# A change to a kernel

A Trainium2 kernel in Tile. Each change is traced through the code before it is run; then its result is given, and at the end why.

## The inputs

From the reference program:

~~~python
D_MODEL = 1024
BATCH = 1
SEQ = 512
DEPTH = 1
CHUNK = 64
N_META = 16
PAD_FRONT = CHUNK - N_META
SSD_EXPAND = 2
SSD_INNER = SSD_EXPAND * D_MODEL
SSD_HEAD_DIM = 64
SSD_HEADS = SSD_INNER // SSD_HEAD_DIM
SSD_GROUPS = 8
SSD_HPG = SSD_HEADS // SSD_GROUPS
SSD_STATE = 128
SSD_CONV = 4
SSD_GN = SSD_GROUPS * SSD_STATE
SSD_XBC = SSD_INNER + 2 * SSD_GN
POOL_WIDTH = D_MODEL
POOL_WINDOWS = (2, 4, 8, 16)
POOL_GROUPS = len(POOL_WINDOWS)
POOL_GROUP_DIM = POOL_WIDTH // POOL_GROUPS
N_BRANCH = 2
COL_Z = 0
COL_XBC = COL_Z + SSD_INNER
COL_DT = COL_XBC + SSD_XBC
COL_POOL = COL_DT + SSD_HEADS
COL_GATE = COL_POOL + POOL_WIDTH
IN_COLS = COL_GATE + N_BRANCH * D_MODEL
N_EXPERTS = 16
N_EXPERT_GROUPS = 4
EXPERTS_PER_GROUP = N_EXPERTS // N_EXPERT_GROUPS
TOP_K = 2
D_EXPERT = 512
DN_ALPHA = (2.0 * DEPTH) ** 0.25
DN_BETA = (8.0 * DEPTH) ** -0.25
LN_EPS = 1e-5
RMS_EPS = 1e-5
kernel_name = "hybrid_ssd_pool_moe_deepnorm"
~~~

The reference program's inputs, by name, type and shape:

~~~text
x: float32 [1, 512, 1024]
meta_tokens: float32 [16, 1024]
ln_in_g: float32 [1024]
ln_in_b: float32 [1024]
w_router: float32 [1024, 16]
w_in: float32 [1, 1024, 9248]
conv_w: float32 [1, 4, 4096]
conv_b: float32 [1, 4096]
dt_bias: float32 [1, 32]
a_log: float32 [1, 32]
d_skip: float32 [1, 32]
ssd_norm_w: float32 [1, 2048]
w_ssd_out: float32 [1, 2048, 1024]
w_pool: float32 [1, 4, 256, 256]
pool_scale: float32 [1, 1024]
b_gate: float32 [1, 2048]
w_out: float32 [1, 1024, 1024]
ln1_g: float32 [1, 1024]
ln1_b: float32 [1, 1024]
w_exp_gate: float32 [1, 16, 1024, 512]
w_exp_up: float32 [1, 16, 1024, 512]
w_exp_down: float32 [1, 16, 512, 1024]
ln2_g: float32 [1, 1024]
ln2_b: float32 [1, 1024]
~~~

## The kernel

This version passes the check below. Parts that the changes do not touch are left out, as marked.

~~~python
import itertools
import math
from contextlib import ExitStack
import concourse.bass as bass
import concourse.tile as tile
from concourse import mybir
from concourse._compat import with_exitstack
from concourse.masks import make_identity
F32 = mybir.dt.float32
F32R = mybir.dt.float32r
BF = mybir.dt.bfloat16
I32 = mybir.dt.int32
U32 = mybir.dt.uint32
AF = mybir.ActivationFunctionType
OP = mybir.AluOpType
AX = mybir.AxisListType
ENG = mybir.EngineType
D = 1024
NM = 16
S = 512
# ... lines 21 to 33 left out
NE = 16
DE = 512
ALPHA = 2.0 ** 0.25
LN_EPS = 1e-5
EPS2 = LN_EPS / ALPHA ** 2
RMS_EPS = 1e-5
NT = S // 128
NX = 10
CAP = 96
# ... lines 43 to 68 left out
SG = 1
EV = (0, 3, 2)
NPRE = 4
FAR = 65536
SEED = float(0x5F3759DF) - 2.0 ** 22 - 2.0 ** 31
class InOrder:
    def __init__(self, tc, eng):
        self.tc, self.eng = tc, eng
    def __getattr__(self, name):
        f = getattr(self.eng, name)
        return lambda *a, **k: self.tc.keep_in_program_order(f(*a, **k))
@with_exitstack
def hybrid_kernel(ctx, tc, x, meta_tokens, ln_in_g, ln_in_b, w_router, w_in, conv_w, conv_b,
# ... lines 82 to 84 left out
    V, A, G, T, Q = nc.vector, nc.scalar, nc.gpsimd, nc.tensor, nc.sync
# ... lines 86 to 90 left out
    def bcast_row(v, n):
        return bass.AP(tensor=v.tensor, offset=v.offset, ap=[[0, 128], [1, n]])
    consts = ctx.enter_context(tc.tile_pool(name="consts", bufs=1))
    dram = ctx.enter_context(tc.tile_pool(name="dram", bufs=1, space=bass.MemoryType.DRAM))
    rawp = ctx.enter_context(tc.tile_pool(name="raw", bufs=RP))
    ga = ctx.enter_context(tc.tile_pool(name="ga", bufs=1))
# ... lines 97 to 100 left out
    h1_dram = dram.tile([S, D], F32, name="h1_dram")
    s_dram = dram.tile([4, 128, 2, S], F32, name="s_dram")
    o_dram = dram.tile([S, D], F32, name="o_dram")
# ... lines 104 to 107 left out
    G.affine_select(out=mask, in_=mask, pattern=[[1, 128]], compare_op=OP.is_ge, fill=0.0,
                    base=0, channel_multiplier=-1)
# ... lines 110 to 114 left out
    G.affine_select(out=tri, in_=onesb, pattern=[[1, 128]], compare_op=OP.is_ge, fill=0.0,
                    base=-1, channel_multiplier=-1)
    exact = dict(allow_small_or_imprecise_dtypes=True)
    iota_r = consts.tile([128, 128], F32, name="iota_r")
    G.iota(iota_r, pattern=[[1, 128]], base=0, channel_multiplier=0, **exact)
    tokc = consts.tile([128, NT], F32, name="tokc")
    G.iota(tokc, pattern=[[128, NT]], base=-FAR, channel_multiplier=1, **exact)
    tokf = consts.tile([128, NT], F32, name="tokf")
    G.iota(tokf, pattern=[[128, NT]], base=0, channel_multiplier=1, **exact)
    rev4 = consts.tile([128, 4], F32, name="rev4")
    G.iota(rev4, pattern=[[-1, 4]], base=4, channel_multiplier=0, **exact)
    ohs = consts.tile([128, NT, NE], BF, name="ohs")
# ... lines 127 to 131 left out
    jc, epsc, epsq, ixl = (few[:, i:i + 1] for i in range(4))
# ... lines 133 to 139 left out
    wsl = consts.tile([128, NE], F32, name="wsl")
    ixq = [consts.tile([128, NE], I32, name=f"ixq{i}") for i in range(2)]
    wq = [consts.tile([128, NE], F32, name=f"wq{i}") for i in range(2)]
    rest = consts.tile([128, NT], I32, name="rest")
# ... lines 144 to 154 left out
    def rsqrt_steps(r, u, hv, src, scale, eps):
        yield V.tensor_scalar(hv, src, 0.5 * scale, 0.5 * eps, op0=OP.mult, op1=OP.add)
        yield V.tensor_scalar(r.bitcast(I32), hv.bitcast(I32), -0.5, SEED, op0=OP.mult, op1=OP.add)
        for _ in range(3):
            if r.shape[1] == 1:
                yield V.tensor_scalar(u, r, r, hv, op0=OP.mult, op1=OP.mult)
            else:
                yield V.tensor_mul(u, r, r)
                yield V.tensor_mul(u, u, hv)
            if r.shape[1] == 1:
                yield V.tensor_scalar(r, u, -1.5, r, op0=OP.add, op1=OP.mult)
            else:
                yield V.scalar_tensor_tensor(r, u, -1.5, r, op0=OP.add, op1=OP.mult)
    def run(steps):
        for _ in steps:
            pass
    def weave(*steps):
        steps = list(steps)
        while steps:
            steps = [s_ for s_ in steps if next(s_, None) is not None]
    def ln_stats(pool, v, rows=128, e=LN_EPS):
        st = pool.tile([128, 2, 6], F32, name="st", tag="st", bufs=2)
# ... lines 177 to 179 left out
    def ln_scale(pool, st, rows=128, e=LN_EPS, between=None):
        mv = pool.tile([128, 8], F32, name="mv", tag="mv", bufs=2)
        mean, var, r, u, nb, hv = (mv[:rows, i:i + 1] for i in range(6))
# ... lines 183 to 189 left out
    wsp = ctx.enter_context(tc.tile_pool(name="wsp", bufs=3, side="right"))
# ... lines 191 to 203 left out
    def split(src, n=1, E=None, copies=None):
# ... lines 205 to 207 left out
    def split_to(wh, wl, src, n=1, E=None, copies=None):
# ... lines 209 to 220 left out
    def gather(dst, src, ix):
        n = ix.shape[0]
        return G.indirect_dma_start(out=dst[:n], out_offset=None, in_=src, in_offset=off(ix), **lim(src))
    with ExitStack() as p1:
# ... lines 225 to 246 left out
            t = rawp.tile([128, KT, n], F32, name="raw", tag="raw")
# ... lines 248 to 285 left out
        st, yst, yend = {}, {}, {}
# ... lines 287 to 297 left out
            r = rawp.tile([128, KT, 256], F32, name="raw", tag="raw")
# ... lines 299 to 322 left out
        hd = hd_s.enter_context(tc.tile_pool(name="head", bufs=1, side="right"))
# ... lines 324 to 339 left out
        def rows(v, r0, n):
# ... lines 341 to 354 left out
        last_ = {}
        def evac_h(dst, src, k, n):
# ... lines 357 to 363 left out
            E = G if k % 4 < EV[1] else V
# ... lines 365 to 370 left out
        def stats(v, n, o):
            s_ = hd.tile([128, 2, 6], F32, name="st", tag="st", bufs=3)
            for h in range(2):
                V.bn_stats(s_[:n, h, :], v[:n, h * 512:(h + 1) * 512])
            V.bn_aggr(o[:n], s_[:n])
        def chain(i, scale):
            yield from rsqrt_steps(rq[i][:, 0], rq[i][:, 1], rq[i][:, 2], ab[i][:, :, 1], scale, LN_EPS)
        def norm(v, n, i, c):
            V.tensor_scalar(v[:n], v[:n], ab[i][:n, c, 0:1], rq[i][:n, 0, c:c + 1],
                            op0=OP.subtract, op1=OP.mult)
        plain = V, A, G
        V, A, G = (InOrder(tc, e_) for e_ in plain)
        wdr = rawp.tile([128, KT, 4, HEADS], F32, name="raw", tag="raw")
# ... lines 384 to 395 left out
        for t in (2, 3):
            a_ = ab[1][:, t - 2, :]
            nm = sums_[:, t - 2:t - 1]
# ... lines 399 to 424 left out
        for t in (2, 3):
            nm, r, nb = sums_[:, t - 2:t - 1], rq[1][:, 0, t - 2:t - 1], rq[1][:, 3, t - 2:t - 1]
# ... lines 427 to 438 left out
        V, A, G = plain
# ... lines 440 to 449 left out
        for ins in last_.values():
# ... lines 451 to 462 left out
        V.tensor_scalar(du, de, 1.0, None, op0=OP.add)
# ... lines 464 to 466 left out
        V.tensor_scalar(dq, dd, 0.0, None, op0=OP.is_equal)
# ... lines 468 to 472 left out
        V.scalar_tensor_tensor(dv, dv, 0.0, du, op0=OP.max, op1=OP.add)
# ... lines 474 to 476 left out
        V.tensor_scalar(de, dv, acol, None, op0=OP.mult)
# ... lines 478 to 482 left out
        for c0, n in chunks:
            A.activation(dq[:, c0:c0 + n], du[:, c0:c0 + n], AF.Exp, scale=-1.0,
                         bias=du[:, c0 + n - 1:c0 + n])
# ... lines 486 to 517 left out
        def g_pool(gi):
            MARK(f"pool{gi}")
            r = load_win(COL_POOL + gi * 256, 256) if gi else None
            rp = rawp.tile([128, 2, 256], F32, name="raw", tag="raw")
# ... lines 522 to 543 left out
            ze = ga.tile([128, 4, S], F32, name="ze")
            sg = [ze[:, j, :] for j in range(2)]
# ... lines 546 to 558 left out
        for ins in last_.values():
# ... lines 560 to 564 left out
        wr = rawp.tile([128, 3, KT, NE], F32, name="raw", tag="raw")
# ... lines 566 to 582 left out
        def ssd_a(g):
# ... lines 584 to 589 left out
            ze = ga.tile([128, 4, S], F32, name="ze")
# ... lines 591 to 620 left out
            XP = ga.tile([128, 2, NT, 256], F32, name="XP")
# ... lines 622 to 652 left out
            st[g].append((M, ze, X, prev))
        def ssd_b(g):
            MARK(f"ssdb{g}")
            xs, Bt, Ct, (M, ze, X, prev) = st.pop(g)
            zs, ea = ze[:, :2, :], ze[:, 2:, :]
            ys = []
            for j in range(2):
                dg = ss()
                of = ss()
                for c in range(NT):
                    T.matmul(of[:, c * 128:(c + 1) * 128], lhsT=prev[:, c, j * 128:(j + 1) * 128],
# ... lines 664 to 670 left out
                V.tensor_mul(y, of, ea[:, j, :])
                V.scalar_tensor_tensor(y, xs[j][:, NM:], col(C_DS + 2 * g + j), y,
                                       op0=OP.mult, op1=OP.add)
                V.tensor_add(y, y, dg)
                V.tensor_mul(y, y, zs[:, j, :])
                ys.append(y)
# ... lines 677 to 679 left out
            for j in range(2):
                A.activation(sq[j], ys[j], AF.Square)
                nw = col(C_NW + 2 * g + j)
                ends = [A.activation(yH[:, j, :], ys[j], AF.Copy, scale=nw).ins,
                        V.scalar_tensor_tensor(yL[:, j, :], ys[j], nw, yH[:, j, :],
                                               op0=OP.mult, op1=OP.subtract).ins]
            ends.append(V.tensor_add(sq[0], sq[0], sq[1]).ins)
# ... lines 687 to 693 left out
            run(rsqrt_steps(r, u, ve, pr[:, :NT], 1.0 / 256, RMS_EPS))
            yst[g] = (yH, yL, r)
        def g_out(g, wgt=None, ts=range(NT), ps2=()):
            MARK(f"out{g}")
            yH, yL, rstd = yst[g]
            wh, wl = wgt or out_w(g)
            for t, hf in [(t, hf) for t in ts for hf in range(2)]:
# ... lines 701 to 710 left out
                if (t, hf) in POOLED.get(g, ()):
                    f = pre[npre[0] % NPRE][:, :512]
                    npre[0] += 1
                    A.activation(f, ps, AF.Copy, scale=rstd[:, t:t + 1])
# ... lines 715 to 717 left out
                else:
                    last_[V] = V.scalar_tensor_tensor(a, ps, rstd[:, t:t + 1], a, op0=OP.mult, op1=OP.add).ins
        def out_w(g):
            r = rawp.tile([128, 2, D], F32, name="raw", tag="raw")
            Q.dma_start(r, w_ssd_out[0, g * 256:(g + 1) * 256, :].rearrange("(j p) c -> p j c", p=128))
# ... lines 723 to 725 left out
        for q in range(4):
            sg = gate_pair(q)
            gate(COL_GATE + q * 256, C_BG + 2 * q, [sg[:, j, :] for j in range(2)])
            Q.dma_start(s_dram[q], sg)
# ... lines 730 to 746 left out
        for q in range(4):
            sg = gate_pair(q)
            A.dma_start(sg, s_dram[q])
            sg0.append(sg)
# ... lines 751 to 754 left out
        def wo_half(hf):
            for u in range(2):
                r = rawp.tile([128, 4, 512], F32, name="raw", tag="raw")
                Q.dma_start(r, w_out[0, u * 512:(u + 1) * 512, hf * 512:(hf + 1) * 512]
                            .rearrange("(j p) c -> p j c", p=128))
                if hf:
                    with ExitStack() as late:
                        for ins in yend[GROUPS - 1]:
                            late.enter_context(tc.issue_after(ins))
                        wo[hf].append(wcols(split(r)))
                else:
                    if u:
                        w0 = hpool.tile([128, 4, 512], F32R, name="wo", tag="hL0")
                        w1 = [hpool.tile([128, 2, 512], F32R, name="wo", tag=f"hL{i}") for i in (1, 2)]
                        for i in range(2):
                            c = slice(2 * i, 2 * i + 2)
                            split_to(w0[:, c], w1[i], r[:, c], E=[G])
                        wo[hf].append(wcols([w0]) + [[t[:, k, :] for t in w1 for k in range(2)]])
                    else:
# ... lines 774 to 776 left out
                        wo[hf].append(wcols(w))
        wo_half(0)
        mixT = []
        def mix(t):
            MARK(f"mix{t}")
            c = slice(t * 128, (t + 1) * 128)
            mt = ga.tile([128, 2, KT, 128], F32R, name="mt", tag=("ze", "XP", "yHL", "M")[t])
            mixT.append(mt)
            for i in range(2):
                k4 = slice(4 * i, 4 * i + 4)
# ... lines 787 to 793 left out
                last_[A] = A.copy(mt[:, 0, k4], m).ins
                (G if (t, i) in MS else V).tensor_sub(mt[:, 1, k4], m, mt[:, 0, k4])
        def out_mm(t, hf, stages=None, at=()):
            pso = (ss() if PX == 2 else mm()[:, PX, :]) if (t, hf) == (0, 0) else psC.tile([128, 512], F32, name="pso")
            ops = [(k, w, i) for k in range(KT) for w, i in ((0, 0), (1, 0), (0, 1))]
            for n, (k, w, i) in enumerate(ops):
                for r in [r for m, r in at if m == n]:
                    next(stages[r])
                MARK(f"wo{t}{hf}")
# ... lines 803 to 816 left out
        lnp = p1.enter_context(tc.tile_pool(name="lnp", bufs=2, reuse_waits="tile"))
        vt = [lnp.tile([128, D], F32, name=f"v{t}", bufs=1) for t in range(NT)]
        g1B = lnp.tile([128, D], F32, name="g1B", bufs=1)
        b1B = lnp.tile([128, D], F32, name="b1B", bufs=1)
        rawx = [ctx.enter_context(tc.tile_pool(name=f"rawx{i}", bufs=1, side="right", reuse_waits="tile"))
                for i in range(RX)]
        wg, wu, wd = w_exp_gate[0], w_exp_up[0], w_exp_down[0]
        order = [g * 4 + k for k in range(4) for g in range(4)]
        first = rawx[RX - 1].tile([128, 4, 512], F32, name="raw", tag="raw")
        xT = hpool.tile([128, KT, 128], F32, name="xT", tag="hL1")
        xg1 = hpool.tile([128, D], F32, name="xg1", tag="hL2")
        hb = hpool.tile([128, 2, 2048], F32, name="hb", tag="hH")
        early = [hpool.tile([128, 4, 512], F32, name="rawh", tag="hL0"), hb[:, 0, :].rearrange("p (k c) -> p k c", k=4)]
        with tc.high_priority():
            G_ = InOrder(tc, G)
            for t in range(NT):
                G_.dma_start(vt[t], h_dram[t * 128:(t + 1) * 128, :])
            rows2(G_, first, wu[order[0]], 512)
            G_.dma_start(g1B, bcast_row(ln1_g, D))
            last_[G] = G_.dma_start(b1B, bcast_row(ln1_b, D)).ins
        with tc.issue_after(last_[G]):
            G.memset(xg1[:, 768:], 0.0)
            for i, pat in enumerate(([[32, 2], [0, 2], [1, 32]], [[0, 4], [1, 32]])):
                sel = xg1[:, 512 + 128 * i:640 + 128 * i]
                G.iota(sel, pattern=pat, base=64 * i, channel_multiplier=0, **exact)
                V.tensor_scalar(sel, sel, tokf[:, 0:1], None, op0=OP.is_equal)
        with tc.issue_after(last_[A]):
            A.activation(few[:, 6:7], epsc, AF.Exp)
        wg_ = [early[0], wsp.tile([128, 4, 512], F32, name="raww", tag="wh3", bufs=1)]
        wu_ = [early[1], first]
        for r, src, r0 in ((wg_[1], wg[order[0]], 512), (wg_[0], wg[order[0]], 0), (wu_[0], wu[order[0]], 0)):
            rows2(Q, r, src, r0)
        iw = ss()[:, :2 * NE]
        def small(name, n=1, dt=F32):
            return lnp.tile([128, n], dt, name=name, tag=name, bufs=1)
        sta = [lnp.tile([128, 2, 6], F32, name=f"sta{t}", bufs=1) for t in range(NT)]
        def post(t, hf, pso):
            c = slice(hf * 512, (hf + 1) * 512)
            V.scalar_tensor_tensor(vt[t][:, c], vt[t][:, c], ALPHA, pso, op0=OP.mult, op1=OP.add)
            V.bn_stats(sta[t][:, hf, :], vt[t][:, c])
        def rmax(o, i):
            V.tensor_reduce(out=o, in_=i, op=OP.max, axis=AX.X)
        def router(t):
            MARK(f"router{t}")
            v = vt[t]
            hT = lnp.tile([128, KT, 128], F32, name="hT", bufs=1)
            for i in range(2):
# ... lines 864 to 867 left out
                yield
                MARK(f"router{t}")
# ... lines 870 to 872 left out
            with tc.high_priority(offset=HP1) if t == NT - 1 else ExitStack():
                lg, mn = small("lg", NE), small("mn")
                mean, r, nb = ln_scale(lnp, sta[t], between=lambda mean: V.scalar_tensor_tensor(
                    lg, wsum, mean, pl[:, :NE], op0=OP.mult, op1=OP.subtract))
                V.scalar_tensor_tensor(lg, lg, r, wbias, op0=OP.mult, op1=OP.subtract)
                h1 = v
                V.tensor_reduce(out=mn, in_=lg, op=OP.min, axis=AX.X)
                e8 = small("e8", 32).rearrange("p (g c e) -> p g c e", g=4, c=2)
                ex = A.activation(e8, lg.rearrange("p (g e) -> p g e", g=4)[:, :, None, :].to_broadcast([128, 4, 2, 4]),
                             AF.Exp, scale=-1.0, bias=mn)
                exs.append(ex.ins)
                with tc.issue_after(ex.ins):
                    A.activation(v, v, AF.Identity, bias=nb, scale=r)
                if t < NT - 1:
                    G.dma_start(h1_dram[t * 128:(t + 1) * 128, :], h1)
                else:
                    with tc.issue_after(ex.ins):
                        A.dma_start(h1_dram[t * 128:(t + 1) * 128, :], h1)
                e4 = e8[:, :, 0, :]
                ef = e8.rearrange("p g c e -> p g (c e)")
                pr6 = small("pr6", 24).rearrange("p (g e) -> p g e", g=4)
                V.tensor_add(pr6[:, :, 0:4], ef[:, :, 0:4], ef[:, :, 1:5])
                V.tensor_add(pr6[:, :, 4:6], ef[:, :, 0:2], ef[:, :, 2:4])
                gs, gm, gq, gx = small("gs", 4), small("gm"), small("gq", 4), small("gx")
                rmax(gs, pr6)
                rmax(gm, pr6.rearrange("p g e -> p (g e)"))
                V.scalar_tensor_tensor(gq, gs, gm, rev4, op0=OP.is_equal, op1=OP.mult)
                rmax(gx, gq)
                ms = small("ms", NE)
                V.scalar_tensor_tensor(ms.rearrange("p (g e) -> p g e", g=4),
                                       rev4[:, :, None].to_broadcast([128, 4, 4]), gx, e4,
                                       op0=OP.is_equal, op1=OP.mult)
                m8, i8, fi = small("m8", 8), small("i8", 8, U32), small("fi", 2)
                V.max(out=m8, in_=ms)
                V.max_index(out=i8, in_max=m8, in_values=ms)
                V.tensor_copy(fi, i8[:, 0:2])
                oh = [oha[:, t, k, :] for k in range(2)]
                V.tensor_scalar(oh[0], iota_r[:, :NE], fi[:, 0:1], None, op0=OP.is_equal)
                V.scalar_tensor_tensor(ohs[:, t, :], iota_r[:, :NE], fi[:, 1:2], oh[0],
# ... lines 912 to 919 stand in the diff
            for q in range(t):
                T.matmul(pr[:, :NE], lhsT=onesb, rhs=ohs[:, q, :], start=(q == 0), stop=False)
            T.matmul(pr[:, :NE], lhsT=tri, rhs=ohs[:, t, :], start=(t == 0), stop=True)
            R0 = xg1[:, t * 128:(t + 1) * 128]
            e0 = slice(order[0], order[0] + 1)
            with tc.high_priority():
                r0_ins.append(V.scalar_tensor_tensor(R0, iota_r, pr[:, e0], ohs[:, t, e0].to_broadcast([128, 128]),
                                                     op0=OP.is_equal, op1=OP.mult).ins)
            R0s.append(R0)
            yield
            MARK(f"router{t}")
            with tc.high_priority(offset=HP2) if t >= NT - 2 else ExitStack():
                jk = small("jk", 2 * NE)
                den = small("den")
                V.tensor_add(den, m8[:, 0:1], m8[:, 1:2])
                V.reciprocal(den, den)
                V.tensor_scalar(wts[:, t, :], m8[:, 0:2], den, 1.0 / ALPHA, op0=OP.mult, op1=OP.mult)
                for k in range(2):
                    to = small(f"to{k}", 2 * NE)
                    A.activation(to[:, :NE], oh[k], AF.Copy, scale=tokc[:, t:t + 1])
                    A.activation(to[:, NE:], oh[k], AF.Copy, scale=wts[:, t, k:k + 1])
                    rk = rank[:, t, k:k + 1]
                    V.scalar_tensor_tensor(jk[:, k * NE:(k + 1) * NE], oh[k], 1.0, pr[:, :NE],
                                           op0=OP.mult, op1=OP.mult, accum_out=rk)
                    R = lnp.tile([128, 128], F32, name="R", tag=f"R{k}", bufs=1)
                    V.tensor_scalar(R, iota_r, rk, None, op0=OP.is_equal)
                    T.matmul(iw, lhsT=R, rhs=to, start=(t == 0 and k == 0), stop=(t == NT - 1 and k == 1))
            yield
        def x_out(ps, n):
            for k in range(KT):
                o, p = xT[:, k, :n], ps[k // 4][:, k % 4, :n]
                g, b = (gb1[:, i, k:k + 1] for i in range(2))
                if k < 4:
                    A.activation(o, p, AF.Identity, bias=b, scale=g)
                else:
                    last_[V] = V.tensor_scalar(o, p, g, b, op0=OP.mult, op1=OP.add).ins
        def place(t):
            MARK("place")
            if not xps:
                xps.extend(psC.tile([128, 4, 128], F32, name="pso") for _ in range(2))
            for k in range(KT):
                T.matmul(xps[k // 4][:, k % 4, :CAP], lhsT=cols2(vt[t], k), rhs=R0s[t][:, :CAP],
                         start=(t == 0 and k % 4 == 0), stop=(t == NT - 1 and k % 4 == 3))
        def quad(p, lhs, rhs, m, **kw):
            for j in range(4):
                last_['PE'] = T.matmul(p[BK * j:BK * (j + 1), m], lhsT=lhs(j), rhs=rhs(j), **kw).ins
        def gu(ws, ps=None):
            MARK("gu")
            if ps is None:
                ps = psG.tile([128, 256], F32, name="gu")
            for n in range(KT):
                w, k = ws[n // 4], n % 4
                quad(ps, lambda j: xT[:, n, BK * (j // 2):BK * (j // 2) + BK],
                     lambda j: w[:, k, 256 * (j % 2):256 * (j % 2) + 256], slice(0, 256),
                     start=(n == 0), stop=(n == KT - 1))
            return ps
# ... lines 976 to 980 left out
        T_, T = T, InOrder(tc, T)
        for hf in range(2):
            for t in range(1 - hf, NT):
                post(t, hf, out_mm(t, hf, stages, AT[t] if hf else ()))
        for r in LASTS:
            if isinstance(r, str):
                place(int(r))
            else:
                next(stages[r])
        with tc.high_priority():
            x_out(xps, CAP)
        pg0 = gu(wg_, psC.tile([128, 512], F32, name="pso")[:, :256])
        def to_idx(dst, src):
            return V.tensor_scalar(dst, src, float(FAR), None, op0=OP.add)
        MARK("idx")
        ix_ins = to_idx(idx, iw[:, :NE]).ins
        iws = small("iws", 2 * NE)
        V.tensor_copy(iws, iw)
        A.copy(wsl, iw[:, NE:])
        pq = ss()
        for i in range(2):
            sel = xg1[:, 512 + 128 * i:640 + 128 * i]
            T.matmul(pq[:, 2 * NE * i:2 * NE * (i + 1)], lhsT=sel, rhs=iws, start=True, stop=True)
            V.tensor_scalar(ixq[i], pq[:, 2 * NE * i:2 * NE * i + NE], 2.0 + 2.0 * i, few[:, 4 + i:5 + i],
                            op0=OP.mult, op1=OP.add)
            V.tensor_copy(wq[i], pq[:, 2 * NE * i + NE:2 * NE * (i + 1)])
        g1 = gather(xg1, h1_dram[:, :], idx[:CAP, order[1]:order[1] + 1]).ins
        pn = ss()
        for q in range(NT):
            T.matmul(pn[:, :NE], lhsT=onesb, rhs=ohs[:, q, :], start=(q == 0), stop=(q == NT - 1))
# ... lines 1011 to 1013 left out
        c1 = V.tensor_copy(ctab, cnt[0:1]).ins
        T = T_
        with tc.issue_after(c1), tc.issue_after(g1):
            for t in range(NT):
                V.tensor_mul(vt[t], vt[t], g1B)
                V.tensor_add(vt[t], vt[t], b1B)
                G.dma_start(o_dram[t * 128:(t + 1) * 128, :], vt[t])
    rawz = ctx.enter_context(tc.tile_pool(name="rawz", bufs=RZ, reuse_waits="tile"))
    mo = ctx.enter_context(tc.tile_pool(name="mo", bufs=2, reuse_waits="tile"))
    psG = ctx.enter_context(tc.tile_pool(name="psG", bufs=2, space=bass.MemoryType.PSUM, reuse_waits="tile"))
    psT = ctx.enter_context(tc.tile_pool(name="psT", bufs=3, space=bass.MemoryType.PSUM, reuse_waits="tile"))
# ... lines 1025 to 1029 left out
        return lambda shape, dt: pool.tile(list(shape), dt, name="raw", tag=tag, **kw)
    one, two = dict(bufs=1), dict(bufs=2)
    places = ([tile_of(wsp, "wl3", **one)] + [tile_of(rawp, "raw")] * RP
              + [tile_of(rawx[i], "raw") for i in range(RX - 2, -1, -1)]
              + [hb_(1)] + [tile_of(ga, t) for t in ("ze", "XP", "yHL", "M")]
              + [tile_of(wsp, t, **two) for t in ("wh", "wl")] * 2
              + [tile_of(hpool, "hL0"), tile_of(wsp, "wh3", **one), hb_(0), tile_of(rawx[RX - 1], "raw")]
              + [tile_of(rawz, "raw")] * RZ)
    def slot(shape, dt=F32):
        nu[0] += 1
        return places[(nu[0] - 1) % len(places)](shape, dt)
    def fetch(src, n):
        rs = []
        for u in range(2):
            r = slot((128, n // 128, src.shape[1]))
            if n == 512:
                rows2(Q, r, src, u * n)
            else:
                Q.dma_start(r, src[u * n:(u + 1) * n, :].rearrange("(k p) c -> p k c", p=128))
            rs.append(r)
        return rs
    YS = [mo.tile([128, 768], F32, name=f"ys{i}", bufs=1) for i in range(2)]
    hT = mo.tile([128, 4, 128], F32, name="hT", bufs=1)
    XG = [mo.tile([128, D], F32, name="xg", bufs=1), xg1]
    G.memset(XG[0], 0.0)
    def scatter(dst, src, ix, **kw):
        n = ix.shape[0]
        return G.indirect_dma_start(out=dst, out_offset=off(ix), in_=src[:n], in_offset=None, **lim(dst), **kw)
    def xprep(xg, n=CAP):
        MARK("xprep")
        ps = []
        for i in range(2):
            ps.append(psT.tile([128, 4, 128], F32, name="pt"))
            for k in range(4):
                T.transpose(ps[i][:, k, :n], cols2(xg[:n], 4 * i + k), ident[:n, :n])
        x_out(ps, n)
    gu3 = psG.tile([128, 256], F32, name="gu3", bufs=1)
    py3 = psY.tile([128, 256], F32, name="py3")
    def count(i):
        with tc.issue_after(last_['PE']):
            cnts[i] = nc.values_load(ctab[0:1, order[i]:order[i] + 1], engines=[ENG.PE], min_val=0, max_val=S)
    def third_block(i):
        if not i:
            return ExitStack()
        with ExitStack() as both:
            both.enter_context(tc.issue_after(last_["PE"]))
            both.enter_context(tc.If(cnts[i] > 2 * BK))
            return both.pop_all()
    def gu_third(i, ws):
        with third_block(i):
            for q, w2 in enumerate(ws):
                for n in range(KT):
                    w, k = w2[n // 4], n % 4
                    quad(gu3, lambda j: xT[:, n, 2 * BK:3 * BK], lambda j: w[:, k, 128 * j:128 * j + 128],
                         slice(128 * q, 128 * q + 128), start=(n == 0), stop=(n == KT - 1))
        return gu3
    def gu_all(src):
        ws = fetch(src, 512)
        ps = psG.tile([128, DE], F32, name="gu")
# ... lines 1089 to 1091 left out
    def silu(pg, n=256):
        MARK("act")
        sg = mo.tile([128, DE], F32, name="sg", bufs=SG)
        A.activation(sg[:, :n], pg[:, :n], AF.Silu)
        return sg
    def act(pg, pu, n=256, p3=None, sg=None):
        sg = sg or silu(pg, n)
        V.tensor_mul(sg[:, :n], sg[:, :n], pu[:, :n])
        if p3 is not None:
            A.activation(sg[:, 256:384], p3[:, :128], AF.Silu)
            V.tensor_mul(sg[:, 256:384], sg[:, 256:384], p3[:, 128:])
        return sg
    def htr(h, n=3):
        MARK("htr")
        p = psT.tile([128, 4, 128], F32, name="pt")
        for k in range(n):
            T.transpose(p[:, k, :], h[:, k * 128:(k + 1) * 128], ident)
        if n:
            A.copy(hT[:, :n], p[:, :n])
    def htr_split(h, hhl):
        MARK("htr")
# ... lines 1113 to 1124 left out
    def down(i, ws):
        MARK("down")
        p = psY.tile([128, 512], F32, name="py")
        for n in range(4):
            u, k = n // 2, n % 2
            w = ws[u]
            quad(p, lambda j: hT[:, k, 2 * BK * (j // 2) + BK * u:2 * BK * (j // 2) + BK * u + BK],
                 lambda j: w[:, k, 512 * (j % 2):512 * (j % 2) + 512], slice(0, 512), start=(n == 0), stop=(n == 3))
        with third_block(i):
            for n in range(4):
                w, k = ws[n // 2], n % 2
                quad(py3, lambda j: hT[:, 2, BK * n:BK * n + BK], lambda j: w[:, k, 256 * j:256 * j + 256],
                     slice(0, 256), start=(n == 0), stop=(n == 3))
        return p
    def down_all(src):
        ws = fetch(src, 256)
        p = [psG.tile([128, 512], F32, name="pye", tag="gu") for _ in range(2)]
# ... lines 1142 to 1146 left out
    def down_split(us, hhl):
        MARK("down")
        py = [psG.tile([128, 512], F32, name="pye", tag="gu")[:CAP] for _ in range(2)]
        for u in range(2):
# ... lines 1151 to 1154 left out
            for k, n, hf in ms:
                x_, ww = ((0, wh), (0, wl), (1, wh))[n]
                T.matmul(py[hf], lhsT=hhl[:, x_, 2 * u + k, :], rhs=ww[:, k, hf * 512:(hf + 1) * 512],
                         start=(u == 0 and k == 0 and n == 0), stop=(u == 1 and k == 1 and n == 2))
        return py
    def fl(v):
        return v.rearrange("p a b -> p (a b)")
    def apart(ins, n):
        for o in [o for a in adds[-n:] for o in a]:
            tc.declare_no_dep(ins, o, reason="experts of different groups have no token in common")
        if len(adds) > n:
            for o in adds[-n - 1]:
                tc.add_manual_dep(ins, o.name,
                                  mybir.DependencyInfo(mybir.DependencyClass.Sync, mybir.DependencyReason.DATA),
                                  reason="the last expert of the group")
    def add_rows(p, i):
        ys = YS[i % 2]
        both = []
        for q, (c, n) in enumerate(((slice(0, 512), 2), (slice(512, 768), 4))):
            A.activation(ys[:, c], (p, py3)[q], AF.Copy, scale=col_of(wq[q], i))
            sc = scatter(o_dram[:, :].rearrange("s (h c) -> (s h) c", h=n), ys[:, c], col_of(ixq[q], i),
                         compute_op=OP.add).ins
            apart(sc, 3)
            both.append(sc)
        tc.declare_no_dep(both[1], both[0], reason="different tokens")
        adds.append(both)
        return both
    gb2 = []
    def ln2_cols():
        mv = mo.tile([128, 8], F32, name="mv", tag="mv", bufs=5)
        return [mv[:, i:i + 1] for i in range(8)], mv[:, 0:2]
    def scale_steps(c, st=None, shift=False):
        mean, var, _, r, u, nb, hv, _ = c
        if st is not None:
            yield V.bn_aggr(st[1], st[0])
        yield from rsqrt_steps(r, u, hv, var, 1.0 if st else 1.0 / D, EPS2)
        if shift and st:
            yield V.scalar_tensor_tensor(nb, mean, -1.0, r, op0=OP.mult, op1=OP.mult)
        elif shift:
            yield V.tensor_mul(nb, mean, r)
    def ln2_apply(v, o, mean, r, c=slice(0, D)):
        V.scalar_tensor_tensor(o[:, c], v[:, c], mean, gb2[0][:, c], op0=OP.subtract, op1=OP.mult)
        V.scalar_tensor_tensor(o[:, c], o[:, c], r, gb2[1][:, c], op0=OP.mult, op1=OP.add)
    def gather_o(og, ix, E):
        E.memset(og, 0.0)
        gather(og, o_dram[:, :], ix)
        return og
    def add_part(py, w_, og, on, st, hf):
        c = slice(hf * 512, (hf + 1) * 512)
        V.scalar_tensor_tensor(on[:, hf, :], py[hf], w_, og[:, c], op0=OP.mult, op1=OP.add)
        V.bn_stats(st[:, hf, :], on[:, hf, :])
    def finish_rows(py, w_, ix, og):
        on, st = spare[0], bn_tile()
        for hf in range(2):
            add_part(py, w_, og, on, st, hf)
        scatter(o_dram[:, :], fl(on), ix)
        c, ag = ln2_cols()
        weave(scale_steps(c, (st, ag)))
        ln2_apply(fl(on), og, c[0], c[3])
# ... lines 1214 to 1299 stand in the diff
        efl = ov[:, 88:89 + NX]
        cmpt = ov[0:1, 104:104 + NX * NE].rearrange("p (j e) -> p j e", e=NE)
        V.tensor_scalar(ntx, cnt, float(CAP), None, op0=OP.is_gt)
        for lim in range(CAP + 128, S, 128):
            V.scalar_tensor_tensor(ntx, cnt, float(lim), ntx, op0=OP.is_gt, op1=OP.add)
        V.tensor_tensor_scan(inc, ones[:, :NE], ntx, 0.0, op0=OP.mult, op1=OP.add)
        V.tensor_sub(base, inc, ntx)
        for t in range(NT):
            for k in range(2):
                V.scalar_tensor_tensor(jk2, oha[:, t, k, :], 1.0, base, op0=OP.mult, op1=OP.mult,
                                       accum_out=bk[:, t, k:k + 1])
        V.scalar_tensor_tensor(sx, bk, 128.0, rank, op0=OP.mult, op1=OP.add)
        V.tensor_scalar(sx, sx, 1.0 - CAP, None, op0=OP.add)
        V.scalar_tensor_tensor(sx, rank, float(CAP), sx, op0=OP.is_ge, op1=OP.mult)
        V.tensor_scalar(sx, sx, -1.0, None, op0=OP.add)
        V.tensor_tensor(out=cmpt, in0=inc[0:1, None, :].to_broadcast([1, NX, NE]),
                        in1=iota_r[0:1, 0:NX, None].to_broadcast([1, NX, NE]), op=OP.is_le)
        V.tensor_reduce(out=efl[0:1, 1:1 + NX], in_=cmpt, op=OP.add, axis=AX.X)
        V.tensor_scalar(efl[0:1, 1:1 + NX], efl[0:1, 1:1 + NX], float(NE - 1), None, op0=OP.min)
        V.tensor_copy(efl[0:1, 0:1], inc[0:1, NE - 1:NE])
        V.tensor_copy(etab, efl[0:1, :])
    def col_of(v, i):
        return v[:, order[i]:order[i] + 1]
    def ix_of(i):
        return idx[:CAP, order[i]:order[i] + 1]
    adds = []
    overflow()
    plain = V, A, G, Q, T
    T = InOrder(tc, T)
# ... lines 1329 to 1335 stand in the diff
        pg = gu(wg2) if i else pg0
        if i:
            count(i)
            htr(hs.pop(i - 1))
        pu = gu(wu2)
        hs[i] = act(pg, pu, p3=gu_third(i, (wg2, wu2)))
# ... lines 1342 to 1385 stand in the diff
    nu[0] = after
    with tc.For_i(0, nx, 1) as j:
        ex = nc.values_load(etab[0:1, bass.ds(j + 1, 1)], engines=[ENG.SP], min_val=0, max_val=NE - 1)
        scatter(o_dram[:, :], fl(on), ixl[:CAP])
        V.memset(ixl, FAR)
        sr = mo.tile([128, NT, 2], F32, name="sr", bufs=1)
        V.tensor_scalar(sr, sx, jc, None, op0=OP.subtract)
        V.tensor_scalar(jc, jc, 128.0, None, op0=OP.add)
        pi = psT.tile([128, 512], F32, name="pt")
        for t in range(NT):
            for k in range(2):
                R = fl(spare[0])[:, 128 * k:128 * k + 128]
                V.tensor_scalar(R, iota_r, sr[:, t, k:k + 1], None, op0=OP.is_equal)
                tw = mo.tile([128, 2], F32, name="twx")
                V.tensor_copy(tw[:, 0:1], tokc[:, t:t + 1])
                V.tensor_copy(tw[:, 1:2], wts[:, t, k:k + 1])
                T.matmul(pi[:, 0:2], lhsT=R, rhs=tw, start=(t == 0 and k == 0), stop=(t == NT - 1 and k == 1))
        ixx = mo.tile([128, 1], I32, name="ixx", bufs=1)
        wx = mo.tile([128, 1], F32, name="wx", bufs=1)
        to_idx(ixx, pi[:, 0:1])
        V.tensor_copy(wx, pi[:, 1:2])
        V.memset(XG[0], 0.0)
        gather(XG[0], h1_dram[:, :], ixx)
        ox = gather_o(slot((128, 2, D))[:, 0, :], ixx, V)
        xprep(XG[0], 128)
        e1 = bass.ds(ex, 1)
        hx = act(gu_all(wg[e1].rearrange("o d f -> (o d) f")), gu_all(wu[e1].rearrange("o d f -> (o d) f")), DE)
        htr(hx, 4)
        p = down_all(wd[e1].rearrange("o d f -> (o d) f"))
        finish_rows(p, wx, ixx, ox)
DBG = lambda *a: None
MARK = lambda *a: None
_INS = ["x", "meta_tokens", "ln_in_g", "ln_in_b", "w_router", "w_in", "conv_w", "conv_b", "dt_bias",
        "a_log", "d_skip", "ssd_norm_w", "w_ssd_out", "w_pool", "pool_scale", "b_gate", "w_out",
        "ln1_g", "ln1_b", "w_exp_gate", "w_exp_up", "w_exp_down", "ln2_g", "ln2_b"]
_OUTS = [((1, S, D), "float32")]
def kernel(**inputs):
# ... lines 1423 to 1429 left out
    for name in _INS:
        a = _np.ascontiguousarray(inputs[name])
        arrays[f"in_{name}_dram"] = a
        args.append(nc.dram_tensor(f"in_{name}_dram", a.shape, _mybir.dt.from_np(a.dtype), kind="ExternalInput").ap())
    for i, (shape, dtype) in enumerate(_OUTS):
        dt = _mybir.dt.from_np(_np.dtype(dtype))
        args.append(nc.dram_tensor(f"out_{i}_dram", shape, dt, kind="ExternalOutput").ap())
# ... lines 1437 to 1440 left out
~~~

## The check

Each version is built for the chip and then run in the instruction-level simulator with its race detector on. The run must end, and the outputs must be finite and agree with the reference within bounds. A version can fail by a data race, a semaphore race, a deadlock, NaN or inf, wrong values, a read of memory that it has not written, or a refusal by the build. The simulator fills memory that was never written with NaN and refuses most reads of bytes that still belong to an earlier tile. Tile gives a tile its slot at its first write; tiles of one tag take their slots in the order in which the code first writes them, while other ready work may be reordered; a deadlock over slots is found when the kernel is built.

## Change 1, to the kernel above

~~~diff
--- before.py
+++ after.py
@@ -912,8 +912,11 @@
                                        op0=OP.is_equal, op1=OP.add)
                 V.tensor_scalar(oh[1], iota_r[:, :NE], fi[:, 1:2], None, op0=OP.is_equal)
             with tc.high_priority(offset=-3000):
-                V.scalar_tensor_tensor(rest[:, t:t + 1], ohs[:, t, NE - 1:NE], float(FAR), tokf[:, t:t + 1],
-                                       op0=OP.mult, op1=OP.add)
+                rf, r1 = tokf[:, t:t + 1], small("rf")
+                for e_ in order[-3:]:
+                    o_ = rest[:, t:t + 1] if e_ == order[-1] else r1
+                    V.scalar_tensor_tensor(o_, ohs[:, t, e_:e_ + 1], float(FAR), rf, op0=OP.mult, op1=OP.add)
+                    rf = o_
             yield
             MARK(f"router{t}")
             pr = ss()
@@ -1214,86 +1217,47 @@
         scatter(out, og, ix)
     def bn_tile():
         return mo.tile([128, 2, 6], F32, name="st", tag="st", bufs=3)
-    def finish(py, w_, ix, og, on, o):
-        MARK("fin")
-        junk = fl(spare[0])
-        mv = mo.tile([128, NT + 1, 2], F32, name="mvf", bufs=1)
-        rs = mo.tile([128, 4, NT + 1], F32, name="rsf", bufs=1)
-        st, st0 = bn_tile(), bn_tile()
-        def sums(t):
-            mean, var, nm = mv[:, t + 1, 0:1], mv[:, t + 1, 1:2], rs[:, 3, t + 1:t + 2]
-            A.activation(junk, o[t], AF.Copy, scale=1.0 / D, accum_out=mean)
-            yield A.activation(nm, mean, AF.Copy, scale=-D ** -0.5)
-            A.activation(junk, o[t], AF.Square, bias=nm, scale=D ** -0.5, accum_out=var)
-        PC = 1024
-        pieces = [slice(c, c + PC) for c in range(0, D, PC)]
-        def root(i):
-            A.activation(rs[:, 0, i:i + 1], mv[:, i, 1:2], AF.Sqrt, bias=epsc)
-        def scales(i, neg=False):
-            r, u, hv, nb = (rs[:, k, i:i + 1] for k in range(4))
-            yield V.tensor_scalar(hv, mv[:, i, 1:2], EPS2, -0.5, op0=OP.add, op1=OP.mult)
-            yield V.reciprocal(r, r)
-            yield V.tensor_scalar(u, r, r, hv, op0=OP.mult, op1=OP.mult)
-            yield V.tensor_scalar(r, u, 1.5, r, op0=OP.add, op1=OP.mult)
-            if neg:
-                yield V.tensor_scalar(nb, r, mv[:, i, 0:1], -1.0, op0=OP.mult, op1=OP.mult)
-        def norm(i, v, src=None):
-            for c in pieces:
-                yield V.tensor_scalar(v[:, c], (v if src is None else src)[:, c], mv[:, i, 0:1], rs[:, 0, i:i + 1],
-                                      op0=OP.subtract, op1=OP.mult)
-        def scaled(i, v):
-            A.activation(v, v, AF.Identity, bias=rs[:, 3, i:i + 1], scale=rs[:, 0, i:i + 1])
-        def gain(v, E):
-            for c in pieces:
-                yield E.tensor_mul(v[:, c], v[:, c], gb2[0][:, c])
-        def parts():
+    class Finish:
+        def __init__(self, rows, junk):
+            self.rows, self.junk, self.n = rows, junk, len(rows)
+            self.mv = mo.tile([128, self.n, 2], F32, name="mvf", bufs=1)
+            self.rs = mo.tile([128, 4, self.n], F32, name="rsf", bufs=1)
+            self.sts = []
+        def stats(self, i):
+            st = bn_tile()
             for hf in range(2):
-                c = slice(hf * 512, (hf + 1) * 512)
-                yield V.scalar_tensor_tensor(on[:CAP, hf, :], py[hf], w_, og[:CAP, c], op0=OP.mult, op1=OP.add)
-                yield V.bn_stats(st[:, hf, :], on[:, hf, :])
-        def stats(s_, v, i):
-            for hf in range(2):
-                yield V.bn_stats(s_[:, hf, :], v[:, hf * 512:(hf + 1) * 512])
-        def store(t):
-            return scatter(out, o[t], rest[:, t:t + 1], compute_op=OP.add).ins
-        for t in range(NT):
-            last_['SP'] = Q.dma_start(o[t], o_dram[t * 128:(t + 1) * 128, :]).ins
-        Q.dma_start(gb2[1], bcast_row(ln2_b, D))
-        st2 = bn_tile()
-        run(stats(st0, o[0], 1))
-        V.bn_aggr(mv[:, 1, :], st0)
-        root(1)
-        run(sums(1))
-        root(2)
-        c1 = scales(1, neg=True)
-        weave(parts(), c1, c1)
-        V.bn_aggr(mv[:, 0, :], st)
-        scaled(1, o[0])
-        root(0)
-        weave(stats(st2, o[2], 3), scales(0), scales(2, neg=True))
-        V.bn_aggr(mv[:, 3, :], st2)
-        s3 = sums(3)
-        next(s3)
-        root(3)
-        run(s3)
-        root(4)
-        scaled(2, o[1])
-        weave(itertools.chain(norm(0, og, fl(on)), gain(og, V)), scales(3, neg=True))
-        scaled(3, o[2])
-        run(gain(o[0], G))
-        sts = [scatter(out, og, ix, compute_op=OP.add).ins]
-        sts.append(store(0))
-        c4 = scales(4, neg=True)
-        weave(gain(o[1], V), c4, c4)
-        scaled(4, o[3])
-        sts.append(store(1))
-        run(gain(o[2], V))
-        sts.append(store(2))
-        run(gain(o[3], V))
-        sts.append(store(3))
-        for n, s_ in enumerate(sts):
-            for o_ in sts[:n]:
-                tc.declare_no_dep(s_, o_, reason="different rows")
+                V.bn_stats(st[:, hf, :], self.rows[i][:, hf * 512:(hf + 1) * 512])
+            V.bn_aggr(self.mv[:, i, :], st)
+        def sums(self, i):
+            mean, var, nm = self.mv[:, i, 0:1], self.mv[:, i, 1:2], self.rs[:, 3, i:i + 1]
+            A.activation(self.junk, self.rows[i], AF.Copy, scale=1.0 / D, accum_out=mean)
+            A.activation(nm, mean, AF.Copy, scale=-D ** -0.5)
+            A.activation(self.junk, self.rows[i], AF.Square, bias=nm, scale=D ** -0.5, accum_out=var)
+        def parts_of(self, c):
+            return self.mv[:, c, 0], self.mv[:, c, 1], *(self.rs[:, k, c] for k in range(4))
+        def scales(self, c):
+            mean, var, r, u, hv, nb = self.parts_of(c)
+            run(rsqrt_steps(r, u, hv, var, 1.0, EPS2))
+            V.scalar_tensor_tensor(nb, mean, -1.0, r, op0=OP.mult, op1=OP.mult)
+        def root(self, c):
+            A.activation(self.rs[:, 0, c], self.mv[:, c, 1], AF.Sqrt, bias=epsc)
+        def steps(self, c):
+            mean, var, r, u, hv, nb = self.parts_of(c)
+            V.tensor_scalar(hv, var, EPS2, -0.5, op0=OP.add, op1=OP.mult)
+            V.reciprocal(r, r)
+            V.tensor_mul(u, r, r)
+            V.tensor_mul(u, u, hv)
+            V.scalar_tensor_tensor(r, u, 1.5, r, op0=OP.add, op1=OP.mult)
+            V.scalar_tensor_tensor(nb, mean, -1.0, r, op0=OP.mult, op1=OP.mult)
+        def scaled(self, i):
+            v = self.rows[i]
+            A.activation(v, v, AF.Identity, bias=self.rs[:, 3, i:i + 1], scale=self.rs[:, 0, i:i + 1])
+        def gain(self, i):
+            V.tensor_mul(self.rows[i], self.rows[i], gb2[0])
+        def store(self, i, ix):
+            self.sts.append(scatter(out, self.rows[i], ix, compute_op=OP.add).ins)
+            for o_ in self.sts[:-1]:
+                tc.declare_no_dep(self.sts[-1], o_, reason="different rows")
     def overflow():
         _, ntx, inc, base, jk2 = (ov[:, n * NE:(n + 1) * NE] for n in range(5))
         bk = ov[:, 80:88].rearrange("p (t k) -> p t k", k=2)
@@ -1329,7 +1293,7 @@
     cnts = {}
     hs = {}
     last = NE - 1
-    for i, e in enumerate(order[:last]):
+    for i, e in enumerate(order[:last - 1]):
         if i:
             gather(XG[(i + 1) % 2], h1_dram[:, :], ix_of(i + 1))
         wg2, wu2 = (fetch(wg[e], 512), fetch(wu[e], 512)) if i else (wg_, wu_)
@@ -1342,44 +1306,98 @@
         xprep(XG[(i + 1) % 2])
         if i:
             add_rows(down(i - 1, fetch(wd[order[i - 1]], 256)), i - 1)
-    e = order[last]
-    wg_, wp_ = fetch(wg[e], 512), fetch(wd[order[last - 1]], 256)
-    wu_, wd_ = fetch(wu[e], 512), fetch(wd[e], 256)
+    i, e = last - 1, order[last - 1]
+    wg2, wu2, w3 = fetch(wg[e], 512), fetch(wu[e], 512), fetch(wd[order[last - 2]], 256)
+    wg_, wp_ = fetch(wg[order[last]], 512), fetch(wd[e], 256)
+    wu_, wd_ = fetch(wu[order[last]], 512), fetch(wd[order[last]], 256)
     r = slot((128, 2, D))
     gb2 += [r[:, 0, :], r[:, 1, :]]
-    fv = [slot((128, 2, D)) for _ in range(3)]
-    fv = [v[:, j, :] for v in fv for j in range(2)]
+    Q.dma_start(gb2[0], bcast_row(ln2_g, D))
+    fv = [slot((128, 2, D)) for _ in range(4)]
+    fv = [v[:, k, :] for v in fv for k in range(2)]
+    for t in range(NT):
+        Q.dma_start(fv[t], o_dram[t * 128:(t + 1) * 128, :])
+    rows3 = fv[NT:NT + 3]
+    for v in rows3:
+        G.memset(v, 0.0)
+    gather(XG[(i + 1) % 2], h1_dram[:, :], ix_of(i + 1))
+    pg = gu(wg2)
+    count(i)
+    htr(hs.pop(i - 1))
+    pu = gu(wu2)
+    V, A, G = (InOrder(tc, e_) for e_ in (V, A, G))
+    hs[i] = act(pg, pu, p3=gu_third(i, (wg2, wu2)))
+    xprep(XG[(i + 1) % 2])
     us = [[slot((128, 2, D), F32R) for _ in range(2)] for _ in range(2)]
     hhl = slot((128, 4, 512), F32R).rearrange("p a c -> p (a c)")[:, :768]
     hhl = hhl.rearrange("p (h k c) -> p h k c", h=2, k=4)
     spare = slot((128, 4, 512))
-    spare = [spare[:, 2 * j:2 * j + 2] for j in range(2)]
+    spare = [spare[:, 2 * k:2 * k + 2] for k in range(2)]
     after = nu[0]
-    og = fv[NT]
-    G.memset(og, 0.0)
-    G.memset(fl(spare[1])[CAP:], 0.0)
-    go = gather(og, o_dram[:, :], ix_of(last)).ins
-    apart(go, 2)
-    pg = gu(wg_)
-    count(last)
-    V, A = (InOrder(tc, e_) for e_ in (V, A))
-    htr(hs.pop(last - 1))
-    sg = silu(pg)
-    for sc in add_rows(down(last - 1, wp_), last - 1):
-        tc.declare_no_dep(sc, go, reason="experts of different groups have no token in common")
-    with tc.issue_after(sc):
-        G.dma_start(gb2[0], bcast_row(ln2_g, D))
+    on = spare[1]
+    V.memset(fl(on)[CAP:], 0.0)
     for w, (wh, wl) in zip(wd_, us):
         A.copy(wh, w)
         V.tensor_sub(wl, w, wh)
+    add_rows(down(i - 1, w3), i - 1)
+    def rows_of(k, ins, n):
+        ins.append(gather(rows3[k], o_dram[:, :], ix_of(last - 2 + k)).ins)
+        return ins[-1]
+    gets = []
+    apart(rows_of(2, gets, 2), 2)
+    rows_of(0, gets, 0)
+    fin = Finish(fv[:NT] + rows3[:2] + [fl(on)], fl(spare[0]))
+    tiles = slice(0, NT)
+    for t in range(NT):
+        fin.stats(t)
+    fin.scales(tiles)
+    pg = gu(wg_)
+    count(last)
+    htr(hs.pop(i))
+    sg = silu(pg)
+    for sc in add_rows(down(i, wp_), i):
+        for g_ in gets:
+            tc.declare_no_dep(sc, g_, reason="experts of different groups have no token in common")
+    for t in range(NT - 1):
+        fin.scaled(t)
+        fin.gain(t)
+    for t in range(2):
+        fin.store(t, rest[:, t:t + 1])
+    rows_of(1, gets, 0)
     act(None, gu(wu_), p3=gu_third(last, (wg_, wu_)), sg=sg)
     htr_split(sg, hhl)
     A.activation(epsq, epsc, AF.Sqrt)
     py = down_split(us, hhl)
-    G, Q = (InOrder(tc, e_) for e_ in (G, Q))
-    on = spare[1]
-    finish(py, col_of(wsl, last)[:CAP], ix_of(last), og, on, fv[:NT])
+    fin.scaled(NT - 1)
+    fin.gain(NT - 1)
+    for t in range(2, NT):
+        fin.store(t, rest[:, t:t + 1])
+    fin.sums(NT)
+    fin.stats(NT + 1)
+    two, end = slice(NT, NT + 2), slice(NT + 2, NT + 3)
+    w_, og, st = col_of(wsl, last)[:CAP], rows3[2], bn_tile()
+    fin.root(two)
+    V.scalar_tensor_tensor(on[:CAP, 0, :], py[0], w_, og[:CAP, 0:512], op0=OP.mult, op1=OP.add)
+    V.bn_stats(st[:, 0, :], on[:, 0, :])
+    fin.steps(two)
+    V.scalar_tensor_tensor(on[:CAP, 1, :], py[1], w_, og[:CAP, 512:], op0=OP.mult, op1=OP.add)
+    V.bn_stats(st[:, 1, :], on[:, 1, :])
+    fin.scaled(NT)
+    V.bn_aggr(fin.mv[:, NT + 2, :], st)
+    fin.root(end)
+    fin.gain(NT)
+    fin.store(NT, ix_of(last - 2))
+    fin.steps(end)
+    fin.scaled(NT + 1)
+    fin.gain(NT + 1)
+    fin.store(NT + 1, ix_of(last - 1))
+    A.activation(og, fl(on), AF.Identity, bias=fin.rs[:, 3, NT + 2:NT + 3], scale=fin.rs[:, 0, NT + 2:NT + 3])
+    fin.rows[NT + 2] = og
+    fin.gain(NT + 2)
+    fin.store(NT + 2, ix_of(last))
     V, A, G, Q, T = plain
+    with tc.issue_after(fin.sts[-1]):
+        last_['SP'] = Q.dma_start(gb2[1], bcast_row(ln2_b, D)).ins
     V.tensor_copy(ixl[:CAP], ix_of(last))
     with tc.issue_after(last_['SP']):
         nx = nc.values_load(etab[0:1, 0:1], min_val=0, max_val=NX)
~~~

### Trace

1. Hunks in order.
   - Router: `rest[:, t]` now masks `order[-3:]`, through a new `small("rf")` tile (lnp, bufs 1).
   - `finish` becomes class `Finish`: `mvf` is [128,7,2], `rsf` is [128,4,7], tag `st` is kept.
   - Main loop: `order[:last - 1]`.
   - Tail: expert 14 is unrolled, `fv` takes four slots instead of three, o_dram rows are read earlier, three gathers go into `rows3`, `add_rows(14)` moves, stores are spread out, and V, A, G run in order while Q does not.
   - `gb2[1]` is loaded last.

2. Router. `order` is 0,4,8,12,1,5,…,3,7,11,15, so `order[-3:]` is 7, 11, 15. Trip 1: r1 = 65536·oh7 + tok. Trip 2: r1 += 65536·oh11, in place, element for element. Trip 3 writes the int32 `rest`. Could FAR be added twice? The three experts lie in groups 1, 2 and 3, and a token's two experts share a group (the code's own reason string), so once at most. A second addition would also stay out of bounds. `o_` is `rest` only for `order[-1]`, so all of `rest` is written. One 4-byte column adds negligible space.

3. Who finishes which token? Rest tokens have both experts among order positions 0..12. The `fv[t]` loads stand after the loop, whose last trip (i=13) ran `add_rows(down(12))`. All their contributions are therefore in o_dram, and the tracked read waits for them. Tokens of positions 13, 14 and 15 leave through `ix_of(13)`, `ix_of(14)`, `ix_of(15)`. Tokens of rank ≥ 96 in those experts are in neither set, but the overflow loop writes them with a plain `scatter(out, og, ix)`, as it does for any expert's overflow. No row is lost.

4. Expert pipeline. Loop trip 13 gathers and prepares expert 14. The tail at i=14 gathers `XG[1]` for 15, runs `gu(wg2)`, `count(14)`, `htr(hs.pop(13))`, `gu(wu2)`, `act`, `xprep`, and `down(13, w3)`. Then come `gu(wg_)`, `count(15)`, `htr(hs.pop(14))`, `silu`, `down(14, wp_)`. `SG = 1`: is hs[14] overwritten by `silu(pg)`? `htr` reads it first, and the new tile waits for that release. `hT` is rewritten after `down(13)`, a tracked WAR. `cnts[14]` and `cnts[15]` exist before their `third_block`.

5. Gathers of o_dram. `rows_of(2, …)` gathers expert 15 with `apart(…, 2)`: `adds` holds 0..13, so 12 and 13 (groups 0 and 1) are released and adds[11] (expert 14, group 3) is a manual wait. adds[11] in turn waits for adds[7], which waits for adds[3]. That covers group 3. `rows_of(0, gets, 0)`: would `adds[-0:]` strip every dependence? `n` is unused inside `rows_of`, and `apart` is not called for k=0, so this gather keeps its wait on add 13. `add_rows(14)` is freed from the two gathers in `gets`, experts 15 and 7, while it writes rows of group 2: disjoint. `rows_of(1)` follows `add_rows(14)` with full tracking. The `fv` loads read every row, and no declaration frees them from scatters 13 and 14, so their WAR edges stand.

6. Initial contents. `rows3` are memset whole on G, then gathered into [:96], with a tracked WAW between. Rows 96..127 of `on` are set by `V.memset(fl(on)[CAP:])`; the first 96 by the two `scalar_tensor_tensor` lines before each `bn_stats`. `mv[:,4]` comes from `sums`, `mv[:,5]` from `stats(NT+1)`, `mv[:,6]` from `bn_aggr`. `rs[:,0,4:6]` comes from `root(two)` before `steps(two)`. `gb2[0]` is loaded before any `gain`. `gb2[1]` is read only by `ln2_apply` in the loop, after its load.

7. Arithmetic. `scales(slice(0,4))` has r.shape[1] = 4 and takes the `tensor_mul` branch. Its bitcasts act on contiguous `rs[:, k, 0:4]`. `nb = -mean·r` feeds Identity as bias. `steps` computes hv = -(var+EPS2)/2, r = 1/sqrt, r·(1.5 + r²hv): one Newton step. This is the removed code's formula. `sums` divides by D as before. `og` receives the normalised `on` while `on` itself stays raw, which the overflow loop's `scatter(o_dram[:, :], fl(on), ixl[:CAP])` needs. No term is missing.

8. Operand legality. Each read of `py[hf]` on VectorE uses one PSUM input. G touches only SBUF and DRAM. Accumulating DMAs are on G, and the Trainium skill's DMA page ties accumulation to the GpSimd path. That page also warns that concurrent accumulates on the same bytes lose writes. The seven stores into `out`, freed of one another by `declare_no_dep`, name disjoint rows: `rest` excludes 7, 11 and 15, and empty index entries are FAR, out of bounds.

9. Slots. Tail positions: wg2 0-1, wu2 2-3, w3 4-5, wg_ 6-7, wp_ 8-9, wu_ 10-11, wd_ 12-13, r 14, fv 15-18, us 19-22, hhl 23, spare 24. The number of places is L = 13 + RP + RX + RZ; those constants are left out. Can an in-order write wait on a later reader? The V memset of spare at 24 waits for 24-L. For L=20 that is w3[0], read by `down(13)`; for L=18 it is wg_[0], read by `gu(wg_)` and by the third block of `gu_third(last, (wg_, wu_))`. Those PE instructions need `xT`, `hT` and PSUM freed by A or by earlier V work, never V work after the memset. V stalls, then goes on. With L=18, the memset of rows3[2] at 18 waits for wg2[0], freed by `gu(wg2)` and its third block, which need nothing from G's later work.

10. The overflow loop takes seven slots at 25..31. It would meet the still-live `r` (14) only for L from 11 to 17. The old distances, 18..24 against r at 8, gave 10 to 16. So only L = 17 newly breaks, meaning RP+RX+RZ = 4. The deciding lines are left out, so this is a residual risk and not a finding.

11. Order across engines. A: `add_rows(13)`, htr copy, silu, `add_rows(14)`, `scaled(0..2)`. V: stats, scales, gains, then the up product. `scaled` needs V's scales, and these need only the fv loads. T's `gu(wu_)` does not wait for `gain`: it uses a second psG buffer freed by act(14). T's transposes in `htr_split` do wait, for the up product that V issues behind the gains. G: scatter 13, two gathers, scatter 14, stores 0 and 1, gather 14. No edge points backward, so no cycle shows.

12. Names. `two` is rebound after `places` was built with `**two`, already expanded. `st`, `og`, `on`, `r` and `i` are locals or parameters in the functions still called. `plain` restores all five engines. `issue_after(fin.sts[-1])` holds only G instructions, so it does not bind the Q load, which needs no such order: nothing else uses that half of `r` before this load.

13. Weighing. No certain fault appears. The riskiest new accesses are the early fv reads and expert 7's gather beside scatter 14. The three-expert `rest` mask and the tracked RAW and WAR edges close the first, and group disjointness closes the second. The hidden slot count is the remaining doubt, with a deadlock as its form. A pass is expected.

Verdict before the run: it passes the check (chance of passing: 80 in 100).

### Result

The version passed the check.

## Why change 1 passed

A near version deadlocked:

~~~text
DeadlockException: Deadlock detected!
Tile raw_7459 (needed by I-7460, InstDMACopy from kernel.py::1051) is waiting for a slot of tag 'raw' (without tag= or offset=, a tile's tag is its name) of pool 'raw' (bufs=2); all of that tag's slots are held by raw_6607, raw_6609.
Tile raw_7457 (needed by I-7458, InstDMACopy from kernel.py::1051) is waiting for a slot of tag 'wl3' of pool 'wsp' (bufs=1); all of that tag's slots are held by raw_6605.
Tile raw_7508 (needed by I-7509, InstDMACopy from kernel.py::195) is waiting for a slot of tag 'raw' (without tag= or offset=, a tile's tag is its name) of pool 'rawx3' (bufs=1); all of that tag's slots are held by raw_6611.
[cut]
~~~

From that version to this one:

~~~diff
--- before.py
+++ after.py
@@ -913,7 +913,7 @@
                 V.tensor_scalar(oh[1], iota_r[:, :NE], fi[:, 1:2], None, op0=OP.is_equal)
             with tc.high_priority(offset=-3000):
-                rf = tokf[:, t:t + 1]
+                rf, r1 = tokf[:, t:t + 1], small("rf")
                 for e_ in order[-3:]:
-                    o_ = rest[:, t:t + 1] if e_ == order[-1] else small("rf")
+                    o_ = rest[:, t:t + 1] if e_ == order[-1] else r1
                     V.scalar_tensor_tensor(o_, ohs[:, t, e_:e_ + 1], float(FAR), rf, op0=OP.mult, op1=OP.add)
                     rf = o_
@@ -1378,9 +1378,11 @@
     w_, og, st = col_of(wsl, last)[:CAP], rows3[2], bn_tile()
     fin.root(two)
-    add_part(py, w_, og[:CAP], on[:CAP], st[:CAP], 0)
+    V.scalar_tensor_tensor(on[:CAP, 0, :], py[0], w_, og[:CAP, 0:512], op0=OP.mult, op1=OP.add)
+    V.bn_stats(st[:, 0, :], on[:, 0, :])
     fin.steps(two)
-    add_part(py, w_, og[:CAP], on[:CAP], st[:CAP], 1)
+    V.scalar_tensor_tensor(on[:CAP, 1, :], py[1], w_, og[:CAP, 512:], op0=OP.mult, op1=OP.add)
+    V.bn_stats(st[:, 1, :], on[:, 1, :])
     fin.scaled(NT)
-    V.bn_aggr(fin.mv[:CAP, NT + 2, :], st[:CAP])
+    V.bn_aggr(fin.mv[:, NT + 2, :], st)
     fin.root(end)
     fin.gain(NT)
~~~

The easiest place to break is the slot of `rf`. `small` passes `bufs=1`, so one tag has one slot. The loop over `order[-3:]` (7, 11, 15) needs an intermediate twice. Here `small("rf")` runs once per `router(t)`: trip 1 writes `r1`, trip 2 reads and rewrites it in place, and trip 3 reads it into `rest`. No second tile of that tag is needed within a chain. The next `t` waits only for a reader that the code writes earlier.

In the near version `else small("rf")` made a tile on each of trips 1 and 2. The trip 2 instruction writes the second tile, so it needs the slot, and it also reads the first tile, which holds the slot until that read is done. It waits on itself, on every schedule.

The printed message names only `raw`, `wl3` and `rawx3` tiles; the list is cut. The message alone does not show `rf` as the root; the code and the diff do. The diff's second hunk creates no tile: it concerns rows 96..127 of the last tile's statistics, not slots. The listed tiles are likely knock-on waits: line 1051 counts to the `Q.dma_start` of `fetch`, so the tiles that wait there are expert weights, not `rf`. The exact chain is not shown. The deciding rule, that a tile waits while its tag's slots are all held, is in the message; the single slot is in the code. The build found it, so nothing reached a chip.

The trace in hindsight. Step 2 decided it by noting that `r1` is updated "in place", and step 1 noted `bufs 1`; but step 2 tested only arithmetic and space, never a second slot of tag `rf`, so the real risk was closed without being named.

Steps 9 and 10 rested on left-out constants. The count 13 + RP + RX + RZ recounts correctly. The near message gives pool `raw` `bufs=2`, so RP is 2, and names `rawx3`, so RX is at least 4. There are then at least 19 places, which rules out the feared 17 and the sample 18. The pass settles the remaining deadlock doubt of steps 10 and 13.

To carry over. When a loop chains intermediates through a helper that allocates with `bufs=1`, check whether one instruction reads the old tile while writing a new tile of the same tag: that instruction holds the slot it waits for.
